# A change to a kernel

A Trainium2 kernel in Tile. Each change is traced through the code before it is run; then its result is given, and at the end why.

## The inputs

From the reference program:

~~~python
D_MODEL = 1024
BATCH = 1
SEQ = 1024
DEPTH = 2
DEC_BATCH = 8
DEC_SEQ = 4
PAST_LEN = 8192
PAGE_SIZE = 128
N_A_LAYERS = DEPTH // 2
N_B_LAYERS = DEPTH - N_A_LAYERS
GROUP_SIZE = 16
N_GROUPS = D_MODEL // GROUP_SIZE
STATE_N = 64
HEAD_DIM = 64
N_HEADS = D_MODEL // HEAD_DIM
N_KV_HEADS = 4
Q_PER_KV = N_HEADS // N_KV_HEADS
WINDOW = 128
D_FF = 4 * D_MODEL
EPS = 1e-6
DT_MIN = 1e-3
DT_MAX = 1e-1
F32 = jnp.float32
kernel_name = "yoco_s5_swa_sink_decoder_step"
_drawn_inputs = setup_inputs
def setup_inputs(seed: int = 0) -> dict:
    key = jax.random.key(seed)
    ks = jax.random.split(key, 32)
    def nrm(k, shape, scale):
        return jax.random.normal(k, shape, F32) * scale
    n_idx = jnp.arange(STATE_N, dtype=F32)
    a_shape = (N_A_LAYERS, N_GROUPS, STATE_N)
    return {
        "x_prompt": nrm(ks[0], (BATCH, SEQ, D_MODEL), 1.0),
        "x_sample": nrm(ks[1], (DEC_BATCH, DEC_SEQ, D_MODEL), 1.0),
        "state_ssm_re": nrm(ks[2], (N_A_LAYERS, DEC_BATCH, N_GROUPS, STATE_N), 0.5),
        "state_ssm_im": nrm(ks[3], (N_A_LAYERS, DEC_BATCH, N_GROUPS, STATE_N), 0.5),
        "cache_k": nrm(ks[4], (DEC_BATCH, WINDOW, N_KV_HEADS, HEAD_DIM), 1.0),
        "cache_v": nrm(ks[5], (DEC_BATCH, WINDOW, N_KV_HEADS, HEAD_DIM), 1.0),
        "norm_mix": 1.0 + nrm(ks[6], (DEPTH, D_MODEL), 0.02),
        "norm_ffn": 1.0 + nrm(ks[7], (DEPTH, D_MODEL), 0.02),
        "ssm_a_re": -0.5 + nrm(ks[8], a_shape, 0.01),
        "ssm_a_im": math.pi * n_idx + nrm(ks[9], a_shape, 0.01),
        "ssm_log_dt": jax.random.uniform(ks[10], (N_A_LAYERS, N_GROUPS), F32,
                                         minval=math.log(DT_MIN), maxval=math.log(DT_MAX)),
        "ssm_b_re": nrm(ks[11], (N_A_LAYERS, N_GROUPS, STATE_N, GROUP_SIZE), (2 * GROUP_SIZE) ** -0.5),
        "ssm_b_im": nrm(ks[12], (N_A_LAYERS, N_GROUPS, STATE_N, GROUP_SIZE), (2 * GROUP_SIZE) ** -0.5),
        "ssm_c_re": nrm(ks[13], (N_A_LAYERS, N_GROUPS, GROUP_SIZE, STATE_N), (2 * STATE_N) ** -0.5),
        "ssm_c_im": nrm(ks[14], (N_A_LAYERS, N_GROUPS, GROUP_SIZE, STATE_N), (2 * STATE_N) ** -0.5),
        "ssm_d": nrm(ks[15], (N_A_LAYERS, D_MODEL), 0.5),
        "ssm_w_glu": nrm(ks[16], (N_A_LAYERS, D_MODEL, 2 * D_MODEL), D_MODEL ** -0.5),
        "kv_norm": 1.0 + nrm(ks[17], (D_MODEL,), 0.02),
        "w_kv": nrm(ks[18], (D_MODEL, 2 * N_KV_HEADS * HEAD_DIM), D_MODEL ** -0.5),
        "k_norm": 1.0 + nrm(ks[19], (HEAD_DIM,), 0.02),
        "w_q": nrm(ks[20], (N_B_LAYERS, D_MODEL, N_HEADS * HEAD_DIM), D_MODEL ** -0.5),
        "q_norm": 1.0 + nrm(ks[21], (N_B_LAYERS, HEAD_DIM), 0.02),
        "attn_sinks": nrm(ks[22], (N_B_LAYERS, N_HEADS), 0.5),
        "w_o": nrm(ks[23], (N_B_LAYERS, N_HEADS * HEAD_DIM, D_MODEL), (N_HEADS * HEAD_DIM) ** -0.5),
        "w_up": nrm(ks[24], (DEPTH, D_MODEL, D_FF), D_MODEL ** -0.5),
        "w_down": nrm(ks[25], (DEPTH, D_FF, D_MODEL), D_FF ** -0.5),
    }
def setup_inputs(seed=0):
    import zlib
    import numpy as np
    out = dict(_drawn_inputs(seed))
    spreads = {}
    factors = {'ssm_a_re': 14.255, 'kv_norm': 2.865, 'k_norm': 2.827, 'q_norm': 8.0, 'attn_sinks': 8.0}
    for name, (base, spread) in spreads.items():
        noise = np.random.default_rng([zlib.crc32(name.encode()), seed]).standard_normal(out[name].shape)
        drawn = base * np.exp(spread * noise) if base else spread * noise
        out[name] = __import__('jax').numpy.asarray(drawn.astype(out[name].dtype))
    for name, factor in factors.items():
        out[name] = (out[name] * factor).astype(out[name].dtype)
    return out
~~~

## The kernel

This version passes the check below. Parts that the changes do not touch are left out, as marked.

~~~python
import math
from contextlib import ExitStack
import numpy as np
from concourse import mybir
import concourse.bass as bass
F=mybir.dt.float32; R=mybir.dt.float32r; I32=mybir.dt.int32
AF=mybir.ActivationFunctionType; OP=mybir.AluOpType
P=128; D=1024; NT=1056; NB=352; KT=8; DFF=4096; EPS=1e-6
G=64; LC=8; NCH=128
SLOT=2176
TOK=[128*j for j in range(8)]+[NT-P]
NEG=-1e30
SLOPES=[float(2.0**(-8.0*(h+1)/16)) for h in range(16)]
def host_consts():
    p=np.arange(128)
    c=np.zeros((128,128+16+128+2+4+8),np.float32)
    c[:,:128]=np.eye(128)
    c[:,128:144]=(p[:,None]%16==np.arange(16)[None])
    c[0,144:144+64]=1; c[1,144+64:144+128]=1
    c[:,272]=p<64; c[:,273]=p>=64
    hq=p%32
    for v in range(4): c[:,274+v]=np.where(hq<16,np.array(SLOPES,np.float32)[4*v+np.minimum(hq,15)//4],1.0)
# ... lines 23 to 26 left out
    nd=np.where((d>=0)&(d<128),-d,NEG).astype(np.float32)
    q=3-hq%4; ok=(hq<16)[:,None]
    d=q[:,None]+128-p[None]
    ns=np.zeros((128,192),np.float32)
    ns[:,:128]=np.where(ok,np.where((d>=0)&(d<128),-d,NEG),0)
    c2=np.arange(32); kq,kb=3-c2//8,c2%8
    for f in range(2):
        d=q[:,None]-kq[None]; same=kb[None]==(p//32+4*f)[:,None]
        ns[:,128+32*f:160+32*f]=np.where(ok,np.where(same&(d>=0),-d,NEG),0)
    sel=np.zeros((16,512),np.float32)
    for v in range(4):
# ... lines 38 to 40 left out
class Core:
    def __init__(self, ctx, tc, I, consts):
        self.tc=tc; self.nc=nc=tc.nc; self.ctx=ctx; self.I=I
        g=self.g=ctx.enter_context(tc.tile_pool(name="g",bufs=1))
        self.pools=ExitStack(); ctx.enter_context(self.pools)
        self.dp=ctx.enter_context(tc.tile_pool(name="dp",bufs=1,space=bass.MemoryType.DRAM))
        ctx.enter_context(tc.manual_schedule())
        self.x=[g.tile([P,NT],F,name=f"x{i}") for i in range(KT)]
        self.nsm=0
        self.small=g.tile([P,248],F,name="small")
        self.C=consts
        self.cst=g.tile([P,286],F,name="cst"); nc.sync.dma_start(self.cst,consts['cst'])
# ... lines 53 to 58 left out
        self.gcol=g.tile([P,48],F,name="gcol")
        self.ex=g.tile([P,1216],F,name="ex"); self.ex2=g.tile([P,848],F,name="ex2")
        self.accs=g.tile([P,2*NT],F,name="accs"); self.acc=self.accs[:,0:NT]; self.sqx=self.accs[:,NT:2*NT]
        self.new_rt()
        self.cs=g.tile([P,32],F,name="cs")
        nc.vector.memset(self.cs[:,0:1],1.0)
        nc.vector.memset(self.cs[:,1:2],math.pi/2)
        nc.vector.memset(self.cs[:,2:18],-0.5)
        self.ones=self.cs[:,0:1]; self.halfpi=self.cs[:,1:2]; self.mhalf=self.cs[:,2:18]
        self.ntq=0
        self.rtok=self.sm(9)
        self.wi=0; self.wfree=None
    def psum(self, **tags):
        self.pools.close()
        self.pp={t:self.pools.enter_context(self.tc.tile_pool(name="ps_"+t,bufs=n,space=bass.MemoryType.PSUM,reuse_waits="tile")) for t,n in tags.items()}
    auxtag="aux"
    def bank(self, tag=None):
        tag=tag or self.auxtag
        return self.pp[tag].tile([P,512],F,name="b_"+tag,tag="b_"+tag)
    def slot(self, i, dt=F, shape=(P,SLOT)):
        return self.g.tile(list(shape),dt,name=f"S{i}",tag=f"S{i}")
    def wt(self, i, dt=F, shape=(P,1024)):
        return self.g.tile(list(shape),dt,name=f"W{i}",tag=f"W{i}")
    def hl(self, i):
        return self.slot(i,R,(P,2,NT))
    def new_rt(self):
        self.rt=self.g.tile([P,2464],F,name="rt",tag="rt")
        self.rbc=self.rt[:,0:NT]; self.tqa=self.rt[:,NT:2464]
        self.tq=[self.tqa[:,i*NB:(i+1)*NB] for i in range(4)]
    def sm(self,n):
        a=self.small[:,self.nsm:self.nsm+n]; self.nsm+=n; assert self.nsm<=248; return a
    def load(self, i, ap, kt, m):
        t=self.wt(i,F,(P,kt,m))
        self.nc.sync.dma_start(t,ap)
        return t
    def split(self, i, raw, gam=None, eng=None):
        nc=self.nc; kt,m=raw.shape[1],raw.shape[2]
        hi=self.wt(3+i,R,(P,kt,m)); lo=self.wt(6+i,R,(P,kt,m))
        if gam is None:
            nc.scalar.copy(hi,raw)
            (eng or nc.vector).tensor_tensor(lo,raw,hi.bitcast(F),op=OP.subtract)
        else:
            for k in range(kt):
                nc.scalar.mul(hi[:,k,:],raw[:,k,:],gam[:,k:k+1])
            for k in range(kt):
                nc.vector.scalar_tensor_tensor(lo[:,k,:],raw[:,k,:],gam[:,k:k+1],hi[:,k,:].bitcast(F),op0=OP.mult,op1=OP.subtract)
        return hi,lo
    def prep(self, jobs):
        raws={}; ws={}; wid={}; lru=[0,1,2]
        at={}
        for i,j in enumerate(jobs):
            if j.get('w') is None: continue
            c=j.get('wid',lru[0]); lru.remove(c); lru.append(c); wid[i]=c
            at.setdefault(i-j.get('la',3),[]).append((0,i))
            at.setdefault(i-j.get('sa',2),[]).append((1,i))
        def loads(k):
            for o,i in at.get(k,[]):
                if o==0: raws[i]=self.load(wid[i],*jobs[i]['w'])
        def splits(k):
            for o,i in at.get(k,[]):
                if o==1: ws[i]=self.split(wid[i],raws.pop(i),jobs[i].get('gam'),jobs[i].get('eng'))
        for k in range(-3,0): loads(k)
        for k in range(-2,0): splits(k)
        return jobs,ws,loads,splits
    def run(self, st):
        jobs,ws,loads,splits=st
        prev=None
        for i,j in enumerate(jobs):
            loads(i)
            if 'pre' in j: j['pre']()
            if prev is not None: prev()
            splits(i)
            prev=j['mm'](ws.pop(i,None))
        if prev is not None: prev()
    def acc_tile(self):
        return [self.bank("acc") for _ in range(3)]
    late=()
    def mm_tile(self, ps, hi, lo, c0, X, start=True, stop=True, mid=None, kts=None):
        nc=self.nc; K=len(X)
        for k in (kts if kts is not None else range(K)):
            if self.late and k: self.late.pop(0)()
            if mid is not None: mid(k)
            x=X[k]
            for part,w in ((0,hi),(1,hi),(0,lo)):
                wk=w[:,k,c0:c0+P]
                for nb in range(3):
                    nc.tensor.matmul(ps[nb][:,:NB],wk,x[:,part,nb*NB:(nb+1)*NB],
                        start=start and k==0 and part==0 and w is hi, stop=stop and k==K-1 and w is lo)
    def nb(self,ap,i): return ap[:,i*NB:(i+1)*NB]
    def tmp(self):
        t=self.tq[self.ntq%4]; self.ntq+=1; return t
    def xsplit(self, x, i, gam=None):
        t=self.hl(i)
        for p in range(2): self.xpart(x,t,gam,p)
        return t
    def xpart(self, x, t, gam, p):
        nc=self.nc
        if gam is None:
            if p==0: nc.scalar.copy(t[:,0,:],x)
            else: nc.vector.tensor_tensor(t[:,1,:],x,t[:,0,:].bitcast(F),op=OP.subtract)
        else:
            if p==0: nc.scalar.mul(t[:,0,:],x,gam)
            else: nc.vector.scalar_tensor_tensor(t[:,1,:],x,gam,t[:,0,:].bitcast(F),op0=OP.mult,op1=OP.subtract)
    def xsq(self, x, first, tmp=None):
        nc=self.nc; tmp=self.sqx if tmp is None else tmp
        if first: nc.scalar.square(self.acc,x)
        else:
            nc.scalar.square(tmp,x)
            nc.vector.tensor_tensor(self.acc,self.acc,tmp,op=OP.add)
    def rms_tok(self):
        nc=self.nc
        ps=self.bank()
        for j in range(9):
            nc.tensor.matmul(ps[:,j:j+1],self.acc[:,TOK[j]:TOK[j]+P],self.ones,start=True,stop=True)
        r=self.rtok
        nc.vector.tensor_scalar(r,ps[:,:9],1.0/D,EPS,op0=OP.mult,op1=OP.add)
        nc.gpsimd.tensor_tensor(r,r,self.mhalf[:,:9],op=OP.pow)
        return r
    def bcast_tok(self, r, dst):
        nc=self.nc
        for j0,n in ((0,4),(4,4),(8,1)):
            ps=self.bank()
            for j in range(j0,j0+n):
                nc.tensor.transpose(ps[:,(j-j0)*P:(j-j0+1)*P],r[:,j:j+1].to_broadcast([P,P]),self.ident)
            if n>1: nc.scalar.copy(dst[:,j0*P:(j0+n)*P],ps)
            else: nc.scalar.copy(dst[:,1024:1056],ps[:,96:128])
    def mlp(self, w_up, w_down, X, H, final, first_mid=None):
        nc=self.nc; jobs=[]; kr=2 if first_mid else 1
        hs={}; first=[]
        free=list(H)
        def up(i):
            def mm(w):
                ps=self.acc_tile()
                def mid(k):
                    if i==0 and first_mid: first_mid(k)
                    if i==1 and k==kr: self.rms_tok()
                    if i==1 and k==kr+3: self.bcast_tok(self.rtok,self.rbc)
                self.mm_tile(ps,w[0],w[1],0,X,mid=mid)
                def evac():
                    c=free.pop(0); s=self.hl(c); hs[i]=(c,s)
                    for nb in range(3):
                        sl=slice(nb*NB,(nb+1)*NB)
                        t=self.tmp(); q=self.tmp()
                        nc.vector.scalar_tensor_tensor(t,ps[nb][:,:NB],0.0,self.rbc[:,sl],op0=OP.max,op1=OP.mult)
                        nc.scalar.square(s[:,0,sl],t)
                        nc.gpsimd.tensor_tensor(q,t,t,op=OP.mult)
                        nc.vector.tensor_tensor(s[:,1,sl],q,s[:,0,sl].bitcast(F),op=OP.subtract)
                if i==0:
                    first.append(evac); return None
                if i==1: first.pop()()
                return evac
            return dict(w=(w_up[:,i*P:(i+1)*P].rearrange("(k p) m -> p k m",p=P),8,P),mm=mm)
        def down(e,mp):
            def mm(w):
                Hs=[hs[4*e+k][1] for k in range(4)]
                pss=[self.acc_tile(),self.acc_tile()]
                def ev(j):
                    m=2*mp+j
                    for nb in range(3):
                        xn=self.nb(self.x[m],nb)
                        nc.vector.tensor_tensor(xn,xn,pss[j][nb][:,:NB],op=OP.add)
                    if e==7: final(m)
                if e==7 and mp==0:
                    for j in range(2): self.mm_tile(pss[j],w[0],w[1],j*P,Hs,kts=range(3))
                    for j in range(2): self.mm_tile(pss[j],w[0],w[1],j*P,Hs,kts=range(3,4))
                    ev(0)
                else:
                    self.mm_tile(pss[0],w[0],w[1],0,Hs)
                    ev(0)
                    self.mm_tile(pss[1],w[0],w[1],P,Hs)
                if mp==3:
                    for k in range(4): free.append(hs.pop(4*e+k)[0])
                return lambda: ev(1)
            return dict(w=(w_down[e*512:(e+1)*512,mp*256:(mp+1)*256].rearrange("(k p) m -> p k m",p=P),4,256),mm=mm)
        for e in range(8):
            for i in range(4*e+(1 if e else 0),min(4*e+5,32)): jobs.append(up(i))
            for mp in range(4): jobs.append(down(e,mp))
        return jobs
    def ssm(self, out_p, out_s, early):
        nc=self.nc; I=self.I; V=nc.vector; A=nc.scalar; PL=nc.gpsimd; T=nc.tensor
        self.psum(aux=8)
        S=self.Ss=[self.slot(i) for i in range(13)]; W=[self.wt(i) for i in range(9)]; X=self.x; ident=self.ident
        mult,add,sub=OP.mult,OP.add,OP.subtract
        x_t=[s[:,0:2048].rearrange("p (r d) -> p r d",r=2) for s in S[9:13]]
        def pc(t,a,n): return t[:,a:a+n]
        v3=lambda ap,g: ap.rearrange("p (g n) -> p g n",g=g)
        E_=[pc(S[i],0,1024).rearrange("p (c g k) -> p c g k",c=2,g=4) for i in (0,1)]
        U_=[v3(pc(S[i],1024,1152),8) for i in (0,1)]
        PT_=[v3(pc(S[i],0,1024),8) for i in (2,3)]
        Q_=[pc(S[i],1024,1152).rearrange("p (c g t e) -> p c g t e",c=2,g=4,t=9) for i in (2,3)]
        T_=[[W[0][:,0:848],W[6][:,0:848]],[S[i][:,0:848] for i in (4,5)]]
        H_=pc(S[4],1024,1096).rearrange("p (c g k) -> p c g k",c=2,g=4)
# ... lines 251 to 253 left out
        Z_=pc(S[7],0,1024).rearrange("p (c g k) -> p c g k",c=2,g=4)
        zs=v3(pc(S[7],1024,512),4)
        Kd=[pc(S[7],1536+240*i,240) for i in (0,1)]
        pt0=pc(S[8],0,512); pt1=pc(S[8],512,512)
        P_=pc(S[8],1024,1024).rearrange("p (c g t e) -> p c g t e",c=2,g=4,t=8)
# ... lines 259 to 286 left out
        def scatter(ft):
            for h in range(2):
                p0=32*(ft%4)+8*h
                dma(xst[ft//4][p0:p0+8,4-4*h:8-4*h,:],I['x_sample'][:,::-1,ft*128:ft*128+128])
# ... lines 291 to 313 left out
        def samples():
            A.activation(X[0][32:64,0:1024],xs,AF.Square,accum_out=ssq[32:64,8:9])
            V.tensor_scalar(ssq[32:64,8:9],ssq[32:64,8:9],1.0/D,EPS,op0=mult,op1=add)
            PL.tensor_tensor(ssq[32:64,8:9],ssq[32:64,8:9],self.mhalf[32:64,0:1],op=OP.pow)
            sxs=pc(W[3],808,8)[32:64]; V.tensor_scalar(sxs,self.stepx,ssq[32:64,8:9],None,op0=mult)
            pb=self.bank(); T.matmul(pb[:,0:8],self.selx,sxs,start=True,stop=True)
            V.tensor_copy(pc(W[3],800,8),pb[:,0:8])
# ... lines 321 to 327 left out
        are=pc(pr,0,32); aim=pc(pr,32,32); ldt=pc(pr,64,32); dt=pc(pr,96,32)
# ... lines 329 to 335 left out
        MAG=12582912.0
# ... lines 337 to 381 left out
        V.tensor_copy(rho8,mg[:,32:64])
        def cmul(eng,o,a,b,t):
            eng.tensor_tensor(o[0],a[0],b[0],op=mult)
            eng.tensor_tensor(t[0],a[1],b[1],op=mult)
            eng.tensor_tensor(o[1],a[0],b[1],op=mult)
            eng.tensor_tensor(t[1],a[1],b[0],op=mult)
            eng.tensor_tensor(o[0],o[0],t[0],op=sub)
            eng.tensor_tensor(o[1],o[1],t[1],op=add)
        def grow(eng,tab,lo,n,seed,tw):
            t=[tw[i][:,0:32*n].rearrange("p (g e) -> p g e",g=32) for i in range(2)]
            cmul(eng,[tab[:,c,:,lo:lo+n] for c in range(2)],[tab[:,c,:,lo-n:lo] for c in range(2)],
                 [s.unsqueeze(2).to_broadcast([P,32,n]) for s in seed],t)
# ... lines 394 to 402 left out
        for lo,j in ((2,2),(4,3),(8,4)): grow(PL,B16,lo,lo,sd(j),pt)
# ... lines 404 to 406 left out
        V.tensor_tensor(w2,nr,are,op=mult)
# ... lines 408 to 418 left out
        for lo,n,s in ((2,1,1),(3,2,2),(5,4,4)):
# ... lines 420 to 422 left out
        def xs_row(i):
            PL.tensor_tensor(xsb[i].rearrange("p g (r c) -> p r g c",r=8),xst[i].rearrange("p r (g c) -> p r g c",g=8),pc(W[3],800,8).unsqueeze(2).unsqueeze(3).to_broadcast([P,8,8,16]),op=mult)
        xs_row(0)
        for lo,j in ((2,6),(4,7)): grow(PL,A8,lo,lo,sd(j),pt)
# ... lines 427 to 435 left out
        def prelude2():
            pk=self.bank()
            V.memset(sk[0:1,544:672],1.0)
            T.matmul(pk[:,0:16],sk[0:1,544:672],sk[0:1,528:544],start=True,stop=True)
            for v in range(4):
                T.matmul(pk[:,16+v:17+v],sk[0:16,128*v:128*v+128],sk[0:16,512:513],start=True,stop=True)
            A.copy(self.sink,pk[:,0:16]); A.mul(self.nsink,pk[:,0:16],-1.0)
            A.copy(self.sinkS,pk[:,16:20]); A.mul(self.nsinkS,pk[:,16:20],-1.0)
            A.mul(self.gqk[:,0:1],self.gqk[:,0:1],0.125)
            V.tensor_tensor(Dg,self.gcol[:,0:8],self.gcol[:,8:16],op=mult)
            pb=self.bank()
            for c in range(2):
                for h in range(2):
                    T.transpose(pb[:,(2*c+h)*128:(2*c+h+1)*128],hn[:,c,h,:],ident)
            A.copy(pc(ac,1536,512),pb)
        kdd=self.dp.tile([8,16,1920],F,name="kdd")
        sh=[P,4,8,16]
        def gsl(ft): return slice(4*ft,4*ft+4)
        def s1_u(ft):
            for r in range(8):
                A.mul(uf[:,:,r,:],x_t[(7-r)//2][:,(7-r)%2,ft*128:ft*128+128].rearrange("p (g c) -> p g c",g=8),rp[:,7-r:8-r])
        def s1_p(ft,eng=PL,t=None):
            gs=gsl(ft); t=[a[:,0:512].rearrange("p (g t e) -> p g t e",g=4,t=8) for a in t or pt]
            cmul(eng,[P_[:,0],P_[:,1]],[ap9[:,c,gs,0:8].unsqueeze(3).to_broadcast(sh) for c in range(2)],
                 [Bg[:,c,gs,:].unsqueeze(2).to_broadcast(sh) for c in range(2)],t)
        def s1_e(ft,eng=PL,t=None):
            gs=gsl(ft); t=[a[:,0:512].rearrange("p (g t e) -> p g t e",g=4,t=8) for a in t or pt]
            E=E_[ft%2]
            cmul(eng,[E[:,c].rearrange("p g (t e) -> p g t e",e=16) for c in range(2)],[A8[:,c,gs,:].unsqueeze(3).to_broadcast(sh) for c in range(2)],
                 [B16[:,c,gs,:].unsqueeze(2).to_broadcast(sh) for c in range(2)],t)
        def s1_q(ft):
            gs=gsl(ft); sh9=[P,4,9,16]; Q=Q_[ft%2]
            t0=dt0.rearrange("p (g t e) -> p g t e",g=4,t=9); t1=dt1.rearrange("p (g t e) -> p g t e",g=4,t=9)
            a=[ap9[:,c,gs,:].unsqueeze(3).to_broadcast(sh9) for c in range(2)]
            q=[Cq[:,c,gs,:].unsqueeze(2).to_broadcast(sh9) for c in range(2)]
            V.tensor_tensor(Q[:,0],a[0],q[0],op=mult); V.tensor_tensor(t0,a[1],q[1],op=mult)
            V.tensor_tensor(Q[:,1],a[0],q[1],op=mult); V.tensor_tensor(t1,a[1],q[0],op=mult)
            V.tensor_tensor(Q[:,0],Q[:,0],t0,op=add)
            V.tensor_tensor(Q[:,1],Q[:,1],t1,op=sub)
        def s1_bd(ft):
            gs=gsl(ft); b=Bd[ft%2]
            for h in range(2):
                A.copy(b[64*h:64*h+64,:,:,16*h:16*h+16],Bg[64*h:64*h+64,:,gs,:])
        def s1_U(ft):
            U=U_[ft%2]
            for h in range(2):
                pb=self.bank()
                for i in range(4):
                    g=4*h+i
                    T.transpose(pb[:,i*128:i*128+128],uf[:,g,:,:],ident)
                A.copy(U[:,4*h:4*h+4,8:136],v3(pb,4))
            pb=self.bank(); p0=32*(ft%4)
            for g in range(8):
                T.transpose(pb[:,g*16:g*16+16],xsb[ft//4][p0:p0+16,g,:],ident[p0:p0+16,p0:p0+16])
            A.copy(U.rearrange("p g (a b) -> p g a b",b=8)[:,:,0:18:17,:],pb[:,0:128].rearrange("p (g a b) -> p g a b",g=8,a=2))
        kb={}
        def s1_K(ft):
            pb=kb[ft]=self.bank(); Q=Q_[ft%2]
            for gp in range(4):
                for c in range(2):
                    T.matmul(pb[32*gp:32*gp+32,0:128],Bd[ft%2][:,c,gp,:],Q[:,c,gp,0:8,:],start=c==0,stop=c==1)
        def s1_K2(ft):
            pb=kb.pop(ft); k=Kd[ft%2]
            V.scalar_tensor_tensor(k[:,112:128],self.mask16,Dg[:,ft:ft+1],pb[:,0:16],op0=mult,op1=add)
            V.tensor_copy(k[:,128:240],pb[:,16:128])
            kv=kdd[ft]
            dma(kv.rearrange("c (g x) -> g c x",x=240),k)
            for b in range(2):
                dma(T_[ft%2][b],bass.AP(kv.tensor,kv.offset+960*b,[[16,8],[1920,16],[1,848]]))
        def s1_PT(ft):
            PT=PT_[ft%2]
            for h in range(2):
                pb=self.bank()
                pv=pb.rearrange("p (a g c n) -> p a g c n",a=2,g=2,c=2)
                for a in range(2):
                    for c in range(2):
                        T.transpose(pv[:,a,:,c,:],P_[:,c,2*h+a,:,:],ident)
                A.copy(PT[:,4*h:4*h+4,:],v3(pb,4))
        def s2_S(ft):
            PT=PT_[ft%2]; U=U_[ft%2]
            bs=[self.bank() for _ in range(3)]
            for b,gg in ((0,(0,2,4)),(1,(1,3,5)),(2,(6,7))):
                for i,g in enumerate(gg):
                    T.matmul(bs[b][:,i*136:i*136+136],PT[:,g,:],U[:,g,8:144],start=True,stop=True)
            for c in range(2):
                for h in range(2):
                    A.copy(S2[64*h:64*h+64,c,0:3,:],v3(bs[h][64*c:64*c+64,0:408],3))
            for c in range(2):
                for h in range(2):
                    A.copy(S2[64*h:64*h+64,c,3,:],bs[2][64*c:64*c+64,136*h:136*h+136])
            A.copy(Shi[:,:,:,gsl(ft)].rearrange("p c b g -> p c g b"),S2[:,:,:,128:136])
        def s2_rot(ft,part):
            E=E_[ft%2]; Er,Ei=E[:,0],E[:,1]
            t0=dt0[:,0:512].rearrange("p (g k) -> p g k",g=4); t1=dt1[:,0:512].rearrange("p (g k) -> p g k",g=4)
            Sr,Si=S2[:,0,:,0:128],S2[:,1,:,0:128]
            if part:
                for c in range(2):
                    for gp in range(4):
                        V.tensor_tensor_scan(S2[:,c,gp,0:128],rho8[:,4*ft+gp:4*ft+gp+1].to_broadcast([P,128]),Z_[:,c,gp,:],0.0,mult,add)
                cmul(V,[H_[:,c,:,9:137] for c in range(2)],[Sr,Si],[Er,Ei],[t0,t1])
                return
            V.tensor_tensor(Z_[:,0],Sr,Er,op=mult); V.tensor_tensor(t0,Si,Ei,op=mult)
            V.tensor_tensor(Z_[:,1],Si,Er,op=mult); V.tensor_tensor(t1,Sr,Ei,op=mult)
            V.tensor_tensor(Z_[:,0],Z_[:,0],t0,op=add)
            V.tensor_tensor(Z_[:,1],Z_[:,1],t1,op=sub)
        def s2_h(ft):
            for c in range(2):
                A.copy(H_[:,c,:,0:8],h0[:,c,:,gsl(ft)].rearrange("p b g -> p g b"))
        def s3_y(ft,mid):
            A.copy(Hf[:,:,gsl(ft)],H_[:,:,:,136])
            Tt=T_[ft%2]; U=U_[ft%2]; Q=Q_[ft%2]
            for b in range(2):
                if b: mid()
                gg=[(4*b,4*b+2),(4*b+1,4*b+3)]; bs=[self.bank(),self.bank()]
                for i in range(2):
                    for h in range(2):
                        T.matmul(bs[h][:,i*136:i*136+136],Tt[b][:,(gg[h][i]-4*b)*240:(gg[h][i]-4*b)*240+128],U[:,gg[h][i],0:136],start=True,stop=False)
                    for c in range(2):
                        for h in range(2):
                            hs=slice(64*h,64*h+64)
                            T.matmul(bs[h][:,i*136:i*136+136],Q[hs,c,2*b+i,1:9,:],H_[hs,c,2*b+i,0:136],start=False,stop=c==1)
                for h in range(2):
                    A.activation(zy[:,4*b+h:4*b+h+3:2,:],v3(bs[h][:,0:272],2),AF.Gelu_apprx_tanh)
        def s3_zt(ft):
            for h in range(2):
                pb=self.bank()
                for i in range(4):
                    T.transpose(pb[:,i*128:i*128+128],zy[:,4*h+i,8:136],ident)
                A.copy(zt[:,:,64*h:64*h+64].rearrange("p t (g c) -> p g t c",g=4),pb.rearrange("p (g t c) -> p g t c",g=4,t=8))
            pb=self.bank()
            for g in range(8):
                T.transpose(pb[0:8,g*64:g*64+64],zy[0:64,g,0:8],ident[0:64,0:64])
            A.copy(zs[0:8].rearrange("p t (g c) -> p g t c",g=8),pb[0:8,:].rearrange("p (g t c) -> p g t c",g=8,t=4))
        def s3_zT(ft):
            for h in range(2):
                pb=self.bank()
                for i in range(4):
                    T.transpose(pb[:,i*128:i*128+128],zt[:,4*h+i,:],ident)
                A.copy(X[ft][:,0:1024].rearrange("p (k t) -> p t k",t=8)[:,4*h:4*h+4,:],v3(pb,4))
            pb=self.bank()
            for t in range(4):
                T.transpose(pb[:,(3-t)*8:(3-t)*8+8],zs[0:8,t,:],ident[0:8,0:8])
            A.copy(X[ft][:,1024:1056],pb[:,0:32])
        ok=lambda i: 0<=i<8
        zl=self.zs=[]
        def split_z(n):
            for k in range(len(zl),n): zl.append(self.xsplit(X[k],self.ZO[k]))
        s1_p(0,V,[dt0,dt1]); s1_u(0); s1_q(0); s1_PT(0); s1_U(0); s1_e(0,V,[dt0,dt1]); s1_p(1); xs_row(1)
        for i in range(-1,8):
            if ok(i+1): s2_S(i+1)
            if i==-1: s1_bd(0); prelude2()
            if ok(i+2): s1_u(i+2)
            K=lambda: s1_K(i+1) if ok(i+1) else None
            if ok(i): s3_y(i,K)
            else: K()
            if ok(i+1):
                s2_rot(i+1,0); s1_K2(i+1); s2_h(i+1); s2_rot(i+1,1)
            if ok(i+2): s1_bd(i+2); s1_q(i+2); s1_PT(i+2)
            if i==7: early()
            if ok(i): s3_zt(i)
            if ok(i+2): s1_U(i+2)
            if ok(i): s3_zT(i)
            if i==6: split_z(1)
            if i==7: split_z(3)
            if ok(i+2): s1_e(i+2)
            if ok(i+3): s1_p(i+3)
        split_z(8)
        sf=pc(S[7],0,512).rearrange("p (c b g) -> p c b g",c=2,b=8)
        t=[pc(S[7],512+256*i,256).rearrange("p (b g) -> p b g",b=8) for i in range(2)]
        a4=[ap9[:,c,:,4].unsqueeze(1).to_broadcast([P,8,32]) for c in range(2)]
        cmul(PL,[sf[:,0],sf[:,1]],a4,[h0[:,0],h0[:,1]],t)
        PL.tensor_tensor(sf,sf,Shi,op=add)
        ob=pc(S[7],1024,640)
        def states():
            pb=self.bank()
            for c in range(2):
                for h in range(2):
                    T.transpose(pb[:,(2*c+h)*128:(2*c+h)*128+128],sf[:,c,4*h:4*h+4,:],ident)
            A.copy(ob[:,0:512],pb)
            pb=self.bank()
            T.transpose(pb[0:64,0:128],Hf,ident)
            A.copy(ob[0:64,512:640],pb[0:64,0:128])
            for c in range(2):
                for h in range(2):
                    dma(out_s[c][0,4*h:4*h+4].rearrange("b (a g) n -> (b a) (g n)",g=2),ob[:,(2*c+h)*128:(2*c+h)*128+128])
                dma(out_p[c].rearrange("o b (a g) n -> (o b a) (g n)",g=2),ob[32*c:32*c+32,512:640])
        return states
    ZO=[8,0,2,1,3,5,4,6]
    def glu(self, w, final, tail, states):
        nc=self.nc; I=self.I
        xs=self.ex[0:32,0:1024]
        def pre():
            for q in range(4): nc.sync.dma_start(xs[8*q:8*q+8,:],I['x_sample'][:,3-q,:])
        def resid(m,h):
            x_t=[s[:,0:2048].rearrange("p (r d) -> p r d",r=2) for s in self.Ss[9:13]]
            c=slice(m*P,m*P+P)
            if h<2:
                pb=self.bank()
                for i in range(4):
                    r=4*h+i
                    nc.tensor.transpose(pb[:,i*P:i*P+P],x_t[r//2][:,r%2,c],self.ident)
                nc.scalar.copy(self.x[m][:,0:1024].rearrange("p (k t) -> p t k",t=8)[:,4*h:4*h+4,:],pb.rearrange("p (t k) -> p t k",t=4))
                return
            pb=self.bank()
            nc.tensor.transpose(pb[:,0:32],xs[:,c],self.ident[:32,:32])
            nc.scalar.copy(self.x[m][:,1024:1056],pb[:,0:32])
        def job(i):
            m=i//2; gate=i%2==0
            def mm(wt):
                ps=self.acc_tile()
                def mid(k):
                    if i==0 and k==1: states()
                    if i<4 and k>1: resid(2*i+(k-2)//3,(k-2)%3)
                self.mm_tile(ps,wt[0],wt[1],0,self.zs,mid=mid)
                def evac():
                    if gate:
                        for nb in range(3): nc.scalar.activation(self.nb(self.rbc,nb),ps[nb][:,:NB],AF.Sigmoid)
                    else:
                        if i==15: tail()
                        for nb in range(3):
                            t=self.tmp(); xn=self.nb(self.x[m],nb)
                            nc.vector.tensor_tensor(t,ps[nb][:,:NB],self.nb(self.rbc,nb),op=OP.mult)
                            nc.vector.tensor_tensor(xn,xn,t,op=OP.add)
                        final(m)
                return evac
            c0=(D if gate else 0)+m*P
            d=dict(w=(w[:,c0:c0+P].rearrange("(k p) m -> p k m",p=P),8,P),mm=mm)
            if i==0: d['pre']=pre
            return d
        return [job(i) for i in range(16)]
    def kvq(self, X, qs, vs, out):
        nc=self.nc; I=self.I; V=nc.vector; A=nc.scalar; T=nc.tensor; PL=nc.gpsimd
        gkv=self.gcol[:,24:32]; gq=self.gcol[:,32:40]
        self.kf=[self.acc,self.sqx]
        self.q=[None]*8; self.vw=self.ex2[:,0:256]
        self.scb=self.ex[:,64:1216].rearrange("p (j n) -> p j n",j=9)
        t18=self.sm(18); s18=self.sm(18)
        rb=self.rtok.unsqueeze(2).to_broadcast([P,9,2])
        pend=[]
        def norm(dst,g,sq):
            def ms():
                pb=self.bank()
                for j in range(9):
                    T.matmul(pb[:,2*j:2*j+2],sq[:,TOK[j]:TOK[j]+P],self.bones,start=True,stop=True)
                tv=t18.rearrange("p (j h) -> p j h",h=2); sv=s18.rearrange("p (j h) -> p j h",h=2)
                V.tensor_tensor(tv,pb[:,0:18].rearrange("p (j h) -> p j h",h=2),rb,op=OP.mult)
                V.tensor_tensor(tv,tv,rb,op=OP.mult)
                V.tensor_scalar(t18,t18,1.0/64,EPS,op0=OP.mult,op1=OP.add)
                PL.tensor_tensor(s18[:,0:9],t18[:,0:9],self.mhalf[:,0:9],op=OP.pow)
                PL.tensor_tensor(s18[:,9:18],t18[:,9:18],self.mhalf[:,0:9],op=OP.pow)
                PL.tensor_tensor(sv,sv,rb,op=OP.mult)
            def spread():
                A.copy(self.scb.rearrange("p j (h n) -> p (j h) n",h=2),s18.unsqueeze(2).to_broadcast([P,18,64]))
            def bc(i):
# ... lines 690 to 693 left out
                if n>1: d=dst()[:,j0*P:(j0+n)*P]; s=pb
                else: d=dst()[:,1024:1056]; s=pb[:,96:128]
                V.scalar_tensor_tensor(d,d,g,s,op0=OP.mult,op1=OP.mult)
            return [('ms',ms),('sp',spread)]+[('bc',lambda i=i: bc(i)) for i in range(3)]
        def due(k):
            t={-1:'bc',2:'bc',3:'ms',6:'sp'}.get(k)
            if pend and pend[0][0]==t: pend.pop(0)[1]()
        self.pend=pend
        def tile(dst,g,w,gam,first=False,last=False):
            def mm(wt):
                ps=self.acc_tile()
                def mid(k):
                    if first and k==7: self.rms_tok()
                    due(k)
                    if last and self.early and k: self.early.pop(0)()
                self.mm_tile(ps,wt[0],wt[1],0,X,mid=mid)
                def evac():
                    due(-1); due(-1)
                    for nb in range(3): A.copy(self.nb(dst(),nb),ps[nb][:,:NB])
                    t=self.sq7 if last else self.tqa[:,0:NT]
                    A.square(t,dst())
                    pend.extend(norm(dst,g,t))
                return evac
            return dict(w=(w.rearrange("(k p) m -> p k m",p=P),8,P),mm=mm,gam=gam)
        vps=[]
        def vjob(h):
            def mm(wt):
                vps.append(wt)
                if h==0: return None
                ob=[]
                self.v=self.slot(vs)[:,0:2048].rearrange("p (b d) -> p b d",b=8)
                def ev(j):
                    o=ob[j//2][:,(j%2)*256:(j%2)*256+256]
                    A.mul(self.v[:,j,:] if j<8 else self.vw,o,self.rtok[:,j:j+1])
                for j in range(9):
                    if j%2==0: ob.append(self.bank("acc"))
                    o=ob[-1][:,(j%2)*256:(j%2)*256+256]
                    for k in range(8):
                        x=X[k]; hi,lo=vps[k//4]
                        xh=x[:,0,TOK[j]:TOK[j]+P]; xl=x[:,1,TOK[j]:TOK[j]+P]
                        T.matmul(o,xh,hi[:,k%4,:],start=k==0,stop=False)
                        T.matmul(o,xh,lo[:,k%4,:],start=False,stop=False)
                        T.matmul(o,xl,hi[:,k%4,:],start=False,stop=k==7)
                    due(j)
                    if j%2==0 and j>1: ev(j-2); ev(j-1)
                def evac():
                    ev(8)
                    due(-1); due(-1)
                    nc.sync.dma_start(out['v_p'][0].rearrange("p h d -> p (h d)"),self.v[:,7,:])
                    for q in range(4):
                        nc.sync.dma_start(out['v_s'][:,124+3-q].rearrange("b h d -> b (h d)"),self.vw[96+8*q:104+8*q,:])
                return evac
            return dict(w=(I['w_kv'][512*h:512*h+512,256:512].rearrange("(k p) m -> p k m",p=P),4,256),mm=mm,gam=gkv[:,4*h:4*h+4])
        def q(m):
            if self.q[m] is None:
                t=self.slot(qs[m//2])
                self.q[m]=t[:,0:NT]; self.q[m+1]=t[:,NT:2*NT]
            return self.q[m]
        jobs=[tile(lambda t=t: self.kf[t],self.gqk[:,1:2],I['w_kv'][:,128*t:128*t+128],gkv,first=t==0) for t in range(2)]
        jobs+=[vjob(0),vjob(1)]
        nv=len(jobs)+1
        jobs+=[tile(lambda m=m: q(m),self.gqk[:,0:1],I['w_q'][0][:,128*m:128*m+128],gq,last=m==7) for m in range(8)]
        jobs[nv]['sa']=1
        return jobs
    def attn(self, X, out, final):
        nc=self.nc; I=self.I; V=nc.vector; A=nc.scalar; T=nc.tensor; PL=nc.gpsimd
        mult,add,sub=OP.mult,OP.add,OP.subtract
        ident=self.ident; dma=nc.sync.dma_start
        Z=lambda:None
        CH=((0,2),(2,4),(4,6),(6,8))
# ... lines 764 to 787 left out
        st=[[self.sm(4) for _ in range(4)] for _ in range(2)]
        sst=self.sm(8)
        def krow(v): return slice(64*(v%2),64*(v%2)+64)
        def build_k(v,p,eng=PL):
            kf=self.kf[v//2][:,0:1024]; a=krow(v); b=krow(v+p); k=Z.K[v%2]
            A.copy(k[b,0,:],kf[a])
            eng.tensor_tensor(k[b,1,:],kf[a],k[a,0,:].bitcast(F),op=sub)
        def build_q(v,hf,i,eng=PL):
            d=Z.Q[hf]; q=self.q[2*v+i][:,512*hf:512*hf+512]
            A.copy(d[0:64,2*i],q[0:64]); A.copy(d[64:128,2*i+1],q[64:128])
            eng.tensor_tensor(d[64:128,2*i],q[0:64],d[0:64,2*i].bitcast(F),op=sub)
            eng.tensor_tensor(d[0:64,2*i+1],q[64:128],d[64:128,2*i+1].bitcast(F),op=sub)
        def build_bias(v):
            for h in range(4): A.mul(Z.bias[:,h,:],Z.nd,SLOPES[4*v+h])
        live={}
# ... lines 803 to 815 left out
        def soft(s):
            S,k0,den,rd,nm=live[s]
            for h in range(4):
                A.activation(S[:,h,k0:257],S[:,h,k0:257],AF.Exp,bias=nm[:,h:h+1],accum_out=den[:,h:h+1])
        def norm(s):
            S,k0,den,rd,nm=live[s]
            for h in range(4):
                if h%2==0: V.reciprocal(rd[:,h:h+2],den[:,h:h+2])
                V.tensor_scalar(S[:,h,k0:256],S[:,h,k0:256],rd[:,h:h+1],None,op0=mult)
        def trans(s):
            S,k0,*_=live.pop(s)
            for kb in range(k0//128,2):
                pb=self.bank("pt")
                for h in range(4):
                    T.transpose(pb[:,128*h:128*h+128],S[:,h,128*kb:128*kb+128],ident)
                live[s,kb]=pb
        def copy_p(s):
            if s%8: A.copy(Z.PT[:,s%2,0,:],live.pop((s,0)))
            V.tensor_copy(Z.PT[:,s%2,1,:],live.pop((s,1)))
# ... lines 835 to 842 left out
        def split_o(s):
            v,b=divmod(s,8)
            if Z.oh is None: Z.oh=self.g.tile([P,2,2,2,288],R,name="oh",tag="rt")
# ... lines 846 to 867 left out
        def s_load(v):
            nc.sync.dma_start(Z.Kn,I['cache_k'][:,:,v,:].rearrange("b p d -> p b d"))
            nc.sync.dma_start(Z.Vc,I['cache_v'][:,:,v,:].rearrange("b p d -> p b d"))
# ... lines 871 to 896 left out
        def s_soft(v):
            nm,den,rd=live['s']; S=Z.Ss
            for f in range(2):
                A.activation(S[:,f,:],S[:,f,:],AF.Exp,bias=nm[:,f:f+1],accum_out=den[:,f:f+1])
        def s_norm(v):
            nm,den,rd=live['s']; S=Z.Ss
            V.reciprocal(rd,den)
            for f in range(2):
                V.tensor_scalar(S[:,f,0:160],S[:,f,0:160],rd[:,f:f+1],None,op0=mult)
        def s_trans(v):
            S=Z.Ss; pb=self.bank("acc")
# ... lines 908 to 921 left out
        def outk():
# ... lines 923 to 928 left out
            for q in range(4):
                nc.sync.dma_start(out['k_s'][:,124+3-q].rearrange("b h d -> b (h d)"),o[8*q:8*q+8,256:512])
        def early(i):
            if i==0: setup(); dma(Z.nd,self.C['nd']); w_load(0); build_k(0,0,V)
            if i==1: build_k(0,1,V)
            if i==2: build_q(0,0,0,V)
            if i==3: build_q(0,0,1,V)
            if i==4: build_bias(0)
            if i==6: scores(0,"acc"); soft(0)
        self.early=[lambda i=i: early(i) for i in range(7)]
# ... lines 939 to 949 left out
        def w_load(v):
            for h in range(2):
                raws[h]=self.load(h,I['w_o'][0][256*v:256*v+256,512*h:512*h+512].rearrange("(k p) m -> p k m",p=P),2,512)
        def outs(n,last=False):
            for i in range(min(n,len(todo))):
                v,c,m=todo.pop(0)
                pend.append((c,m,oproj(v,c,m),m%4==1 and not last))
        def adds():
            while pend: xadd(*pend.pop(0))
        def chunk(s):
            v,b=divmod(s,8)
            split_o(s)
            if b%2: todo.extend((v,b//2,m) for m in range(8))
        def step(s):
            v,b=divmod(s,8)
            adds()
            if s+1<32: scores(s+1)
            if b==1 and v: wts[v,0]=self.split(0,raws[0],eng=PL)
            if b%2: outs(1)
            trans(s)
            adds()
            copy_p(s)
            if s>28:
                for m in range(4): final(4*((s+1)%2)+m,256*((s-29)//2),256*((s-29)//2)+256,1)
            i=b if v else b-1
            if i==5: s_norm(v)
            if s+1<32: soft(s+1)
# ... lines 977 to 981 left out
            if s>27:
                for m in range(4): final(4*(s%2)+m,256*((s-28)//2),256*((s-28)//2)+256,0)
            if i==6:
                s_pv(v)
                if v<3: s_load(v+1)
            chunk(s)
            if b in (0,1): build_q(v,1,b)
            if b==2: wts[v,1]=self.split(1,raws[1],eng=PL)
            if v<3:
                if b in (2,3): build_k(v+1,b-2)
                if b in (4,5): build_q(v+1,0,b-4)
                if b==6: build_bias(v+1)
            if s>3 and self.pend: self.pend.pop(0)[1]()
            if s==1: outk(); dma(Z.ns,self.C['ns'])
            if s in (8,16):
# ... lines 997 to 1001 left out
            if i==5: s_trans(v)
            if b==4 and v<3: w_load(v+1)
            if s==31: adds()
        def ajob(i):
            def mm(w):
                if i==0:
                    self.psum(sc=2,pt=2,pv=1,acc=3); self.auxtag="acc"
                    start()
                for s in range(4*i,4*i+4): step(s)
                return None
            return dict(mm=mm)
        def tail(w):
            n=len(todo)-8
            for i in range(n): outs(1,True); adds()
            for m in range(4): final(4+m,256,512,1)
            for m in range(9):
                if m<8: outs(1,True); adds(); final(m,512,NT,0)
                if m: final(m-1,512,NT,1)
            self.auxtag="aux"; self.new_rt()
            return None
        return [ajob(i) for i in range(8)]+[dict(mm=tail)]
    def y_out(self, slots, y_p, y_s):
        nc=self.nc; self.late=[]; n=[0]; bufs=[]
        yp=y_p[0].rearrange("(b p) d -> p b d",p=P); ys=y_s.rearrange("b q d -> q b d")
        def part(m,i):
            c=slice(m*P,m*P+P)
            def go():
                if not bufs: bufs.extend(self.slot(k) for k in slots)
                pb=self.bank(); o=bufs[n[0]%len(bufs)]; n[0]+=1
                if i<2:
                    for j in range(4):
                        nc.tensor.transpose(pb[:,j*P:j*P+P],self.x[m][:,(4*i+j)*P:(4*i+j+1)*P],self.ident)
                    nc.scalar.copy(o[:,0:512],pb)
                    nc.sync.dma_start(yp[:,4*i:4*i+4,c],o[:,0:512].rearrange("p (b n) -> p b n",b=4))
                else:
                    nc.tensor.transpose(pb[0:32,0:P],self.x[m][:,1024:1056],self.ident)
                    nc.scalar.copy(o[0:32,0:P],pb[0:32,0:P])
                    for q in range(4): nc.sync.dma_start(ys[3-q][:,c],o[8*q:8*q+8,0:P])
            return go
        def final(m):
            self.late.extend(part(m,i) for i in range(3))
        return final
def yoco_kernel(tc, I, C, out):
    with ExitStack() as ctx:
        c=Core(ctx,tc,I,C)
        g=c.gcol; st=[]
        XS=[7,9,10,11,12,8,0,2]; H=[1,3,5,4,6]
        X=[None]*8
        def x0(m):
            c.xsq(c.x[m],m==0)
            if m<5 or m==7: X[m]=c.xsplit(c.x[m],XS[m],g[:,16+m:17+m])
        def tail():
            for m in (5,6): X[m]=c.xsplit(c.x[m],XS[m],g[:,16+m:17+m])
        jobs=c.glu(I['ssm_w_glu'][0],x0,tail,lambda: st[1]())
        X1=[None]*8
        def x1(m):
            X1[m]=c.xsplit(c.x[m],XS[m]); c.xsq(c.x[m],m==0)
        jobs+=c.mlp(I['w_up'][0],I['w_down'][0],X,H,x1)
        jobs+=c.kvq(X1,H[:4],H[4],out)
        XS2=H[:4]+[XS[i] for i in (0,1,2,5)]; H2=[H[4]]+[XS[i] for i in (3,4,6,7)]
        X2=[None]*8
        def x2(m,a,b,p):
            if X2[m] is None: X2[m]=c.hl(XS2[m])
            c.xpart(c.x[m][:,a:b],X2[m][:,:,a:b],g[:,40+m:41+m],p)
        jobs+=c.attn(XS,out,x2)
        def sq(m): c.xsq(c.x[m],m==0,c.rbc if m%2 else c.sqx)
        up=c.mlp(I['w_up'][1],I['w_down'][1],X2,H2,c.y_out(XS2[:4],out['y_p'],out['y_s']),sq)
        up[0].update(wid=2,la=2,sa=1,pre=lambda: c.psum(acc=6,aux=2),eng=c.nc.gpsimd); up[1].update(wid=0,sa=1); up[2].update(wid=1)
        st.append(None); states=c.ssm([out['re_p'],out['im_p']],[out['re_s'],out['im_s']],lambda: st.__setitem__(0,c.prep(jobs+up)))
        st.append(states)
        c.psum(acc=6,aux=2); c.new_rt()
        c.run(st[0])
        while c.late: c.late.pop(0)()
_INS=['x_prompt','x_sample','state_ssm_re','state_ssm_im','cache_k','cache_v','norm_mix','norm_ffn','ssm_a_re','ssm_a_im','ssm_log_dt',
      'ssm_b_re','ssm_b_im','ssm_c_re','ssm_c_im','ssm_d','ssm_w_glu','kv_norm','w_kv','k_norm','w_q','q_norm','attn_sinks','w_o','w_up','w_down']
_OUTS=[('y_p',(1,1024,1024)),('y_s',(8,4,1024)),('re_p',(1,1,64,64)),('im_p',(1,1,64,64)),('k_p',(1,128,4,64)),('v_p',(1,128,4,64)),
       ('re_s',(1,8,64,64)),('im_s',(1,8,64,64)),('k_s',(8,128,4,64)),('v_s',(8,128,4,64))]
def kernel(**inputs):
    import concourse.bacc as _bacc
    import concourse.tile as _tile
    from concourse.bass_utils import run_bass_kernel_spmd as _run
    nc=_bacc.Bacc("TRN2", target_bir_lowering=False, num_devices=1)
    arrays,I,C,out={},{},{},{}
    for name in _INS:
        a=np.ascontiguousarray(inputs[name])
        arrays[f"in_{name}_dram"]=a
        I[name]=nc.dram_tensor(f"in_{name}_dram",a.shape,mybir.dt.from_np(a.dtype),kind="ExternalInput").ap()
    for name,a in host_consts().items():
        arrays[f"const_{name}_dram"]=a
        C[name]=nc.dram_tensor(f"const_{name}_dram",a.shape,F,kind="ExternalInput").ap()
    for name,shape in _OUTS:
        out[name]=nc.dram_tensor(f"out_{name}_dram",shape,F,kind="ExternalOutput").ap()
# ... lines 1094 to 1098 left out
~~~

## The check

Each version is built for the chip and then run in the instruction-level simulator with its race detector on. The run must end, and the outputs must be finite and agree with the reference within bounds. A version can fail by a data race, a semaphore race, a deadlock, NaN or inf, wrong values, a read of memory that it has not written, or a refusal by the build. The simulator fills memory that was never written with NaN and refuses most reads of bytes that still belong to an earlier tile. Tile gives a tile its slot at its first write; tiles of one tag take their slots in the order in which the code first writes them, while other ready work may be reordered; a deadlock over slots is found when the kernel is built.

## Change 1, to the kernel above

~~~diff
--- before.py
+++ after.py
@@ -117,8 +117,6 @@
         def splits(k):
             for o,i in at.get(k,[]):
                 if o==1: ws[i]=self.split(wid[i],raws.pop(i),jobs[i].get('gam'),jobs[i].get('eng'))
-        for k in range(-3,0): loads(k)
-        for k in range(-2,0): splits(k)
         return jobs,ws,loads,splits
     def run(self, st):
         jobs,ws,loads,splits=st
@@ -127,14 +125,15 @@
             loads(i)
             if 'pre' in j: j['pre']()
             if prev is not None: prev()
+            if 'mid' in j: j['mid']()
             splits(i)
             prev=j['mm'](ws.pop(i,None))
         if prev is not None: prev()
     def acc_tile(self):
         return [self.bank("acc") for _ in range(3)]
     late=()
-    def mm_tile(self, ps, hi, lo, c0, X, start=True, stop=True, mid=None, kts=None):
-        nc=self.nc; K=len(X)
+    def mm_tile(self, ps, hi, lo, c0, X, start=True, stop=True, mid=None, kts=None, K=None):
+        nc=self.nc; K=K or len(X)
         for k in (kts if kts is not None else range(K)):
             if self.late and k: self.late.pop(0)()
             if mid is not None: mid(k)
@@ -147,15 +146,15 @@
     def nb(self,ap,i): return ap[:,i*NB:(i+1)*NB]
     def tmp(self):
         t=self.tq[self.ntq%4]; self.ntq+=1; return t
-    def xsplit(self, x, i, gam=None):
+    def xsplit(self, x, i, gam=None, eng=None):
         t=self.hl(i)
-        for p in range(2): self.xpart(x,t,gam,p)
+        for p in range(2): self.xpart(x,t,gam,p,eng)
         return t
-    def xpart(self, x, t, gam, p):
+    def xpart(self, x, t, gam, p, eng=None):
         nc=self.nc
         if gam is None:
             if p==0: nc.scalar.copy(t[:,0,:],x)
-            else: nc.vector.tensor_tensor(t[:,1,:],x,t[:,0,:].bitcast(F),op=OP.subtract)
+            else: (eng or nc.vector).tensor_tensor(t[:,1,:],x,t[:,0,:].bitcast(F),op=OP.subtract)
         else:
             if p==0: nc.scalar.mul(t[:,0,:],x,gam)
             else: nc.vector.scalar_tensor_tensor(t[:,1,:],x,gam,t[:,0,:].bitcast(F),op0=OP.mult,op1=OP.subtract)
@@ -578,28 +577,35 @@
             A.copy(X[ft][:,1024:1056],pb[:,0:32])
         ok=lambda i: 0<=i<8
         zl=self.zs=[]
-        def split_z(n):
-            for k in range(len(zl),n): zl.append(self.xsplit(X[k],self.ZO[k]))
+        def split_z(n,eng=None):
+            for k in range(len(zl),n): zl.append(self.xsplit(X[k],self.ZO[k],eng=eng))
         s1_p(0,V,[dt0,dt1]); s1_u(0); s1_q(0); s1_PT(0); s1_U(0); s1_e(0,V,[dt0,dt1]); s1_p(1); xs_row(1)
-        for i in range(-1,8):
+        for i in range(-1,7):
             if ok(i+1): s2_S(i+1)
             if i==-1: s1_bd(0); prelude2()
             if ok(i+2): s1_u(i+2)
             K=lambda: s1_K(i+1) if ok(i+1) else None
             if ok(i): s3_y(i,K)
             else: K()
-            if ok(i+1):
-                s2_rot(i+1,0); s1_K2(i+1); s2_h(i+1); s2_rot(i+1,1)
+            s2_rot(i+1,0); s1_K2(i+1); s2_h(i+1); s2_rot(i+1,1)
             if ok(i+2): s1_bd(i+2); s1_q(i+2); s1_PT(i+2)
-            if i==7: early()
+            if i==6: splits(-2)
             if ok(i): s3_zt(i)
             if ok(i+2): s1_U(i+2)
             if ok(i): s3_zT(i)
-            if i==6: split_z(1)
-            if i==7: split_z(3)
             if ok(i+2): s1_e(i+2)
             if ok(i+3): s1_p(i+3)
-        split_z(8)
+            if i==5: first,loads,splits=early(); loads(-3); split_z(1,PL)
+        self.psum(aux=5,acc=3); self.new_rt()
+        loads(-2); loads(-1)
+        split_z(3)
+        first(1)
+        s3_y(7,lambda: None)
+        split_z(5)
+        first(3)
+        s3_zt(7)
+        split_z(7)
+        def rest(): s3_zT(7); split_z(8); splits(-1)
         sf=pc(S[7],0,512).rearrange("p (c b g) -> p c b g",c=2,b=8)
         t=[pc(S[7],512+256*i,256).rearrange("p (b g) -> p b g",b=8) for i in range(2)]
         a4=[ap9[:,c,:,4].unsqueeze(1).to_broadcast([P,8,32]) for c in range(2)]
@@ -619,10 +625,16 @@
                 for h in range(2):
                     dma(out_s[c][0,4*h:4*h+4].rearrange("b (a g) n -> (b a) (g n)",g=2),ob[:,(2*c+h)*128:(2*c+h)*128+128])
                 dma(out_p[c].rearrange("o b (a g) n -> (o b a) (g n)",g=2),ob[32*c:32*c+32,512:640])
-        return states
+        return rest,states
     ZO=[8,0,2,1,3,5,4,6]
-    def glu(self, w, final, tail, states):
+    def glu(self, w, final, tail, rest, states):
         nc=self.nc; I=self.I
+        def first(wt):
+            ps=self.g0=self.acc_tile(); done=[0]
+            def go(n):
+                self.mm_tile(ps,wt()[0],wt()[1],0,self.zs,kts=range(done[0],n),K=8); done[0]=n
+            return go
+        self.glu_first=first
         xs=self.ex[0:32,0:1024]
         def pre():
             for q in range(4): nc.sync.dma_start(xs[8*q:8*q+8,:],I['x_sample'][:,3-q,:])
@@ -642,11 +654,13 @@
         def job(i):
             m=i//2; gate=i%2==0
             def mm(wt):
-                ps=self.acc_tile()
+                ps=self.acc_tile() if i else self.g0
                 def mid(k):
-                    if i==0 and k==1: states()
-                    if i<4 and k>1: resid(2*i+(k-2)//3,(k-2)%3)
-                self.mm_tile(ps,wt[0],wt[1],0,self.zs,mid=mid)
+                    if i==0 and k==4: rest()
+                    if i==0 and k==6: states()
+                    if i in(1,3):
+                        for u in range(3*k//2,3*(k+1)//2): resid(4*(i//3)+u//3,u%3)
+                self.mm_tile(ps,wt[0],wt[1],0,self.zs,mid=mid,kts=None if i else range(3,8),K=8)
                 def evac():
                     if gate:
                         for nb in range(3): nc.scalar.activation(self.nb(self.rbc,nb),ps[nb][:,:NB],AF.Sigmoid)
@@ -660,7 +674,8 @@
                 return evac
             c0=(D if gate else 0)+m*P
             d=dict(w=(w[:,c0:c0+P].rearrange("(k p) m -> p k m",p=P),8,P),mm=mm)
-            if i==0: d['pre']=pre
+            if i==0: d.update(pre=pre,wid=1,eng=nc.gpsimd)
+            if i==1: d['mid']=lambda: self.psum(aux=2,acc=6)
             return d
         return [job(i) for i in range(16)]
     def kvq(self, X, qs, vs, out):
@@ -1052,7 +1067,7 @@
             if m<5 or m==7: X[m]=c.xsplit(c.x[m],XS[m],g[:,16+m:17+m])
         def tail():
             for m in (5,6): X[m]=c.xsplit(c.x[m],XS[m],g[:,16+m:17+m])
-        jobs=c.glu(I['ssm_w_glu'][0],x0,tail,lambda: st[1]())
+        jobs=c.glu(I['ssm_w_glu'][0],x0,tail,lambda: st[1][0](),lambda: st[1][1]())
         X1=[None]*8
         def x1(m):
             X1[m]=c.xsplit(c.x[m],XS[m]); c.xsq(c.x[m],m==0)
@@ -1067,9 +1082,15 @@
         def sq(m): c.xsq(c.x[m],m==0,c.rbc if m%2 else c.sqx)
         up=c.mlp(I['w_up'][1],I['w_down'][1],X2,H2,c.y_out(XS2[:4],out['y_p'],out['y_s']),sq)
         up[0].update(wid=2,la=2,sa=1,pre=lambda: c.psum(acc=6,aux=2),eng=c.nc.gpsimd); up[1].update(wid=0,sa=1); up[2].update(wid=1)
-        st.append(None); states=c.ssm([out['re_p'],out['im_p']],[out['re_s'],out['im_s']],lambda: st.__setitem__(0,c.prep(jobs+up)))
-        st.append(states)
-        c.psum(acc=6,aux=2); c.new_rt()
+        st.append(c.prep(jobs+up))
+        def early():
+            _,ws,loads,splits=st[0]
+            f=[]
+            def first(n):
+                if not f: f.append(c.glu_first(lambda: ws[0]))
+                f[0](n)
+            return first,loads,splits
+        st.append(c.ssm([out['re_p'],out['im_p']],[out['re_s'],out['im_s']],early))
         c.run(st[0])
         while c.late: c.late.pop(0)()
 _INS=['x_prompt','x_sample','state_ssm_re','state_ssm_im','cache_k','cache_v','norm_mix','norm_ffn','ssm_a_re','ssm_a_im','ssm_log_dt',
~~~

### Trace

**1. The hunks.**
- `prep`: the eager `loads(-3..-1)` and `splits(-2,-1)` go. Tags W0..W8.
- `run`: adds `j['mid']()` between `prev()` and `splits(i)`.
- `mm_tile`: `K` argument, which sets the `stop` index.
- `xsplit`/`xpart`: an engine for the low half.
- `ssm`: loop is now `range(-1,7)`. `early()` and `loads(-3)` are at i=5, `splits(-2)` at i=6. Then come `psum(aux=5,acc=3)`, `new_rt()`, `s3_y(7)` interleaved with `first(1)` and `first(3)`, and `s3_zt(7)`. `rest` is deferred.
- `glu`: `first`, k restricted to 3..7 for job 0, resid moved to jobs 1 and 3, `wid=1`, and `psum(aux=2,acc=6)` as job 1's `mid`.
- `yoco_kernel`: `st[0]` is built before `ssm`, and `st[1]` is the pair.

**2. Do all names exist when used?** `st.append(c.prep(jobs+up))` fills `st[0]` before `c.ssm` calls `early`. `glu` ran earlier, so `c.glu_first` is set; it is an instance attribute and takes one argument. `splits` is bound at i=5 and used at i=6. `ws[0]` is written by `splits(-2)` at i=6, and `first(1)` reads it afterwards. `run` pops it only in job 0. `st[1][0]` is called inside `run`, after the append.

**3. Weight slots.** `lru` starts [0,1,2]. Job 0 takes 1, leaving [0,2,1]. Job 1 takes 0, job 2 takes 2, job 3 takes 1.
- Load 0 goes to W1; its split goes to W4 and W7.
- Load 1 goes to W0; its split, in `rest`, goes to W3 and W6.
- Load 2 goes to W2; its split, by `splits(0)`, goes to W5 and W8.
- Job 3's load at `loads(0)` reuses W1, whose raw was read by split 0. Job 4's load at `loads(1)` reuses W0 after `rest` has read it in job 0.

T_[0] lives in W0 and W6 and is last read by `s3_y(6)`. `loads(-2)` follows the loop, so W0 is free.

**4. Do the earlier W writes kill live ssm data?** In the passing code all loads and splits of `prep` came at i=7, before `s3_zt(7)`. Hence zy, zt, zs, ap9, h0, Shi and Hf, all read after that, are likely not in W0..W4, W6 or W7, unless their reads need neither those writes nor the work behind them. For W4 and W7 at i=6, the only moved-past work is `s3_zt(6)`, `s3_zT(6)` and `s3_y(7)`, which read S tiles and names on that list; this likely closes. For W1 at the end of i=5, the readers in i=6 include S2 (1088 floats, too large for a 1024 W tile), E_, dt0/dt1, rho8, Bd, Dg and Kd. Where dt0, rho8 and Bd live is left out. `s1_u`, `s1_U`, `s1_e`, `s1_q` and `s1_p` have all reached ft=7, so the 1024-float operands are dead. W1 remains an unseen place with no printed line against it.

**5. z slots,** ZO=[8,0,2,1,3,5,4,6].
- z0 to S8 at i=5: pt0, pt1 and P_ were last used by `s1_PT(7)` and `s1_e(7)`, both in i=5 above the split. X[0] was complete at i=0.
- z1 to S0 and z2 to S2 before `s3_y(7)`: that call reads U_[1]=S1, Q_[1]=S3, T_[1]=S4,S5 and H_=S4. There is no overlap.
- z3 to S1 and z4 to S3 come after `s3_y(7)`.
- z5 to S5 and z6 to S4 come after `s3_zt(7)`; X[6] was finished at i=6.
- z7 to S6 in `rest`, after `s3_zT(7)`.

Could zt be in S5, or in `ex`, which `pre` overwrites before `rest`? Its line is left out. zy (8*136=1088) and zt (1024) total 2112 of 2176, which would fit S6, but this is not printed. S5 and `ex` stay an open point.

**6. S7.** zs is at 1024:1536, sf at 0:512, t at 512:1024 and ob at 1024:1664. sf is now computed before `rest`, but does not touch zs. ob does overlap zs; `rest` runs at k=4 and `states` at k=6, so zs is read before `A.copy(ob[:,0:512],pb)`. x0(0) writes S7 only in job 2.

**7. Accumulation.** `first(1)` runs k=0 with start; `first(3)` runs k=1,2; job 0 runs k=3..7 with `K=8`, so stop falls at k=7. Start fires only at k==0. Is another `first_mm` possible in those three banks meanwhile? The transposes and `s3_y(7)` use the five aux banks, and no other acc tile is taken. The Trainium skill says `first_mm` clears only its own bank, so the partial sums hold. `self.zs` has 7 entries until k=4, when `rest` appends the eighth; X[7] is indexed at k=7.

**8. PSUM pools.** 5+3=8 banks, then 2+6=8. Does job 1's `mid` close the pool under g0? `prev()`, which reads g0, precedes `j['mid']()`, and the next `acc_tile()` follows it. The kb bank of `s1_K(7)` was popped by `s1_K2(7)` in i=6.

**9. Cycles.** PE at k=7 waits for z7, which needs ACT and DVE after the transposes of `s3_zT(7)`; those precede on PE. The `splits(-1)` writes need W3 and W6, whose last readers are `xs_row(1)` or earlier and `s3_y(6)`. GpSimd's split of job 0 needs only the W1 load. None of these waits points forward in program order.

**10. new_rt moved up.** The slot passes at its first write, the sigmoid in job 0's evac, after every ssm reader including `states`. This closes.

**11. resid.** For i=1, k=0 gives range(0,1), k=1 range(1,3), k=7 range(10,12): u=0..11, m=0..3. For i=3, `4*(i//3)`=4, m=4..7. The m=0 evac runs in job 2 and the m=1 evac in job 4. x1 goes to S9, overwriting x_t only after job 3's last resid. All x[m] overwritten were already split into z.

**12. Shifted rotation downstream.** Before attention there are 16+64+12=92 weighted jobs. Job 91 was on slot 1 and is now on slot 0, with hi and lo in W3 and W6; slot 2 jobs are unchanged. Does `early` in `kvq` conflict? `w_load(0)` writes raw W0 and W1, both already split by then. W3 and W6 are next written by a `split(0)`; a use in `setup` or `start` is left out. `up[0..2]` have explicit wids, and attention's last splits are at s=25,26, before ajob 7's load of W0.

**13. Operands.** GpSimd subtracts SBUF tensors only. No PSUM operand reaches it.

**14. Weighing.** No printed line yields a fault. The riskiest access is the deferred `s3_zT(7)` read of zt and zs after `pre`, `splits(0)` and `split_z(7)`. zs is closed by `rest` at k==4 before `states` at k==6; zt's place is unprinted, as is the content of W1 at i=5. The slots the diff picks are consistent with both being safe. The forecast is a pass, with that residue.

Verdict before the run: it passes the check (chance of passing: 79 in 100).

### Result

The version passed the check.

## Why change 1 passed

A near version deadlocked:

~~~text
DeadlockException: Deadlock detected!
Tile W1_2656 (needed by I-2657, InstDMACopy from kernel.py::92) is waiting for a slot of tag 'W1' (without tag= or offset=, a tile's tag is its name) of pool 'g' (bufs=1); all of that tag's slots are held by W1_2336.
Tile S9_2460 (needed by I-2461, InstActivation from kernel.py::159) is waiting for a slot of tag 'S9' (without tag= or offset=, a tile's tag is its name) of pool 'g' (bufs=1); all of that tag's slots are held by S9_94.
[cut]
~~~

From that version to this one:

~~~diff
--- before.py
+++ after.py
@@ -602,4 +602,5 @@
         first(1)
         s3_y(7,lambda: None)
+        split_z(5)
         first(3)
         s3_zt(7)
@@ -658,5 +659,6 @@
                     if i==0 and k==4: rest()
                     if i==0 and k==6: states()
-                    if 0<i<5 and k>1: resid(2*(i-1)+(k-2)//3,(k-2)%3)
+                    if i in(1,3):
+                        for u in range(3*k//2,3*(k+1)//2): resid(4*(i//3)+u//3,u%3)
                 self.mm_tile(ps,wt[0],wt[1],0,self.zs,mid=mid,kts=None if i else range(3,8),K=8)
                 def evac():
@@ -674,5 +676,5 @@
             d=dict(w=(w[:,c0:c0+P].rearrange("(k p) m -> p k m",p=P),8,P),mm=mm)
             if i==0: d.update(pre=pre,wid=1,eng=nc.gpsimd)
-            if i==1: d['mid']=lambda: self.psum(acc=6,aux=2)
+            if i==1: d['mid']=lambda: self.psum(aux=2,acc=6)
             return d
         return [job(i) for i in range(16)]
~~~

The riskiest place is how long the `x_t` views stay live. They lie in `self.Ss[9:13]`, and `x0` later gives S9 to X[1] (`XS=[7,9,...]`). `final(1)` belongs to job 3's evac, which `run` calls as `prev()` in iteration 4, before job 4's `mm`.

The passing version runs `resid` only for `i in(1,3)`. Each job covers u=0..11, so job 1 does m=0..3 and job 3 does m=4..7. The last read of S9 thus precedes the first write of its successor. The kernel before the change was safe the same way: `i<4` ended in job 3.

The near version used `0<i<5`. In job 4, k=2..7 gave m=6 and 7, whose `resid` transposes read `x_t` after the X[1] write in program order. That write waits for S9_94 to be released, and the release needs those later reads. The message shows it: S9_2460, needed by an InstActivation, waits on S9_94. The W1 line is likely a consequence: a later weight load waits for a raw tile whose split copy sits behind the blocked activation on ScalarE.

The rule comes from the message and the slot behaviour stated with the check: a bufs=1 slot is handed on only after all of the old tile's readers. The effects of `split_z(5)` and the `psum` order taken alone were not run.

On a chip. No chip run of this version is shown, and a pass in the simulator leaves that open.

The trace in hindsight. Step 11 decided it: it places `resid` in jobs 1 and 3 and the S9 write after "job 3's last resid", exactly the order that the near version broke. Step 9 is false in one clause: the GpSimd split of job 0 does not need only the W1 load. `split` computes `lo` from `raw` and `hi`, so it also waits for `nc.scalar.copy(hi,raw)` on ScalarE. That copy comes earlier in program order, so this adds no cycle. Recounted: u=0..11, 92 weighted jobs before attention, job 91 moving from slot 1 to slot 0, and 8 PSUM banks in both layouts.

Steps 4, 5, 12 and 14 rested partly on left-out lines: the homes of zt, dt0, rho8 and Bd, and what `setup` and `start` use. The pass settles, for the simulator, that W1 at i=5, S5, `ex` and the W5/W8 split do no damage to live data. It does not show where those views are.

To carry over. When reads of an old bufs=1 tile are moved to later jobs, find the first write of the next tile with that tag, counting evacs that run one iteration late, and check that every old read stands before it or does not need that write or the work behind it on its engine.
